# A change to a kernel

A Trainium2 kernel in Tile. Each change is traced through the code before it is run; then its result is given, and at the end why.

## The inputs

From the reference program:

~~~python
D_MODEL = 1024
BATCH = 1
SEQ = 512
DEPTH = 2
GRID_W = 64
CTX_LEN = 256
N_MOD = 6
FFN_HIDDEN = -(-8 * D_MODEL // (3 * 256)) * 256
NORM_EPS = 1e-6
FOURIER_WIDTH = D_MODEL // 2
FOURIER_GROUPS = 4
FOURIER_GROUP_DIM = FOURIER_WIDTH // FOURIER_GROUPS
SSD_HEAD_DIM = 64
SSD_INNER = 3 * D_MODEL // 2
SSD_HEADS = SSD_INNER // SSD_HEAD_DIM
SSD_GROUPS = 4
SSD_HEADS_PER_GROUP = SSD_HEADS // SSD_GROUPS
SSD_STATE = 128
SSD_CONV = 5
SSD_CHUNK = 128
SSD_XBC = SSD_INNER + 2 * SSD_GROUPS * SSD_STATE
DT_MIN = 0.001
DT_MAX = 0.1
EVEN_IN = FOURIER_WIDTH + SSD_INNER + SSD_XBC + 2 * SSD_HEADS
EVEN_SPLIT = [FOURIER_WIDTH, FOURIER_WIDTH + SSD_INNER, FOURIER_WIDTH + SSD_INNER + SSD_XBC]
EVEN_OUT = FOURIER_WIDTH + SSD_INNER
ATTN_HEADS = D_MODEL // 128
ATTN_QK_DIM = 64
ATTN_V_DIM = 2 * ATTN_QK_DIM
QK_WIDTH = ATTN_HEADS * 2 * ATTN_QK_DIM
ATTN_WIDTH = ATTN_HEADS * ATTN_V_DIM
ATTN_SCALE = ATTN_QK_DIM ** -0.5
Q_BLOCK = 128
ROPE_BASE = 10000.0
~~~

The reference program's inputs, by name, type and shape:

~~~text
x: float32 [1, 512, 1024]
c: float32 [1, 1024]
ctx: float32 [1, 256, 1024]
c_ctx: float32 [1024]
mod_w: float32 [2, 1024, 6144]
mod_b: float32 [2, 6144]
norm_g: float32 [2, 4, 1024]
ffn_w_gate: float32 [2, 1024, 2816]
ffn_w_up: float32 [2, 1024, 2816]
ffn_w_down: float32 [2, 2816, 1024]
ev_w_in: float32 [1, 1024, 4656]
ev_conv_w: float32 [1, 5, 2560]
ev_conv_b: float32 [1, 2560]
ev_dt_bias: float32 [1, 2, 24]
ev_a_log: float32 [1, 2, 24]
ev_d_skip: float32 [1, 2, 24]
ev_gnorm_g: float32 [1, 1536]
ev_w_out: float32 [1, 2048, 1024]
od_w_in: float32 [1, 1024, 4096]
od_lambda: float32 [1, 4, 64]
od_subln_g: float32 [1, 128]
od_conv_w: float32 [1, 31, 512]
od_conv_b: float32 [1, 512]
od_cnorm_g: float32 [1, 512]
od_cnorm_b: float32 [1, 512]
od_w_out: float32 [1, 1536, 1024]
~~~

## The kernel

This version passes the check below. Parts that the changes do not touch are left out, as marked.

~~~python
import math
from contextlib import ExitStack
import concourse.bass as bass
import concourse.tile as tile
from concourse import mybir
from concourse._compat import with_exitstack
F32 = mybir.dt.float32
F32R = mybir.dt.float32r
I32 = mybir.dt.int32
AF = mybir.ActivationFunctionType
ALU = mybir.AluOpType
AX = mybir.AxisListType
# ... lines 13 to 15 left out
SEQ = 512
CTX = 256
T = SEQ + CTX
KT = 8
NH = 22
EPS = 1e-6
GW = 384
# ... lines 23 to 48 left out
def backbone_kernel(ctx, tc, xt, vec, dtrow, dskip, lam, w_mod, w_gate, w_up, w_down, w_in0, w_out0, w_in1, w_out1,
                    consts, dft_c, dft_l, rope, out):
    nc = tc.nc
    def pool(es, name, bufs=1, space=None, side=None):
        kw = {}
        if space is not None:
            kw["space"] = space
        if space is not DRAM:
            kw["reuse_waits"] = "tile"
        if side is not None:
            kw["side"] = side
        return es.enter_context(tc.tile_pool(name=name, bufs=bufs, **kw))
    dram = pool(ctx, "dram", 1, DRAM)
    cst = pool(ctx, "cst")
    big = pool(ctx, "big")
# ... lines 64 to 81 left out
    def split(raw, hi, lo, eng=None):
        nc.scalar.copy(hi, raw)
        (eng or nc.vector).tensor_tensor(out=lo, in0=raw, in1=f32(hi), op=SUB)
    class Weights:
        def __init__(self, es, raw, n, pool_every=0, haste=0):
            self.haste = haste
            self.p = pool(es, "wp", side="right")
            self.raw_bufs, self.n, self.every, self.count = raw, n, pool_every, 0
        def raw(self, src, n=1024):
            r = self.p.tile([128, 1024], F32, tag="raw", name="raw", bufs=self.raw_bufs)
            self.last = nc.sync.dma_start(out=r[:, 0:n], in_=src).ins
            return r
        def unit(self, src):
            r = self.r = self.raw(src)
            w = self.p.tile([128, 2, 1024], F32R, tag="w", name="w", bufs=self.n)
            hi, lo = w[:, 0], w[:, 1]
            self.count += 1
            with tc.high_priority(offset=self.haste):
                split(r, hi, lo, nc.gpsimd if self.every and self.count % self.every == 0 else None)
            return hi, lo
    def mm3(parts, lhs, rhs, start, stop):
# ... lines 103 to 109 stand in the diff
        r = [(ps[:, LAT], LAT)]
        if nt == T:
            r.append((ps[:, CTXS], CTXS))
        return r
    def proj(dst, unit, xh, xl):
        hi, lo = unit
        hi = hi.rearrange("p (k m) -> p k m", k=KT)
        lo = lo.rearrange("p (k m) -> p k m", k=KT)
        for k in range(KT):
            mm3(dst, (hi[:, k, :], lo[:, k, :]), (xh[:, k, :], xl[:, k, :]), k == 0, k == KT - 1)
    def proj_blocks(ps, unit, xh, xl, nt):
        for b in BLK[:nt // 256]:
            proj([(ps[:, b], b)], unit, xh, xl)
    mod = cst.tile([128, 2, 2, 6, KT], F32, name="mod")
    silc = cst.tile([128, KT, 2], F32, name="silc")
    gate_g = cst.tile([128, 2, 2, 2, KT], F32, name="gate_g")
    in_g = cst.tile([128, 2, 2, 2, KT], F32, name="in_g")
    nc.scalar.activation(silc, vcol(V_C, 16).rearrange("p (k w) -> p k w", w=2), AF.Silu)
    def mod_done(l, w, j):
        if j in (1, 4):
            n = 0 if j == 1 else 2
            nc.vector.scalar_tensor_tensor(out=in_g[:, l, w, j // 3, :], in0=mod[:, l, w, j, :], scalar=1.0,
                                           in1=vcol(V_NORMG + l * 32 + n * 8, 8), op0=ADD, op1=MUL)
        if j in (2, 5):
# ... lines 134 to 147 stand in the diff
                if w == 0 and k == 0:
                    nc.vector.tensor_scalar(out=acc, in0=raw, scalar1=s, scalar2=None, op0=MUL)
                elif w == 0:
                    nc.vector.scalar_tensor_tensor(out=acc, in0=raw, scalar=s, in1=acc, op0=MUL, op1=ADD)
                elif k == 0:
                    nc.scalar.activation(acc, raw, AF.Identity, scale=s)
                else:
                    nc.scalar.activation(raw, raw, AF.Identity, scale=s)
                    nc.gpsimd.tensor_tensor(out=acc, in0=acc, in1=raw, op=ADD)
# ... lines 157 to 163 stand in the diff
            reds.append(red)
        yield
        yield
        for w, red in enumerate(reds):
            ps = psum1()
            nc.tensor.matmul(ps[:, 0:32], sel, red, start=True, stop=True)
            pk = modp.tile([128, KT, 4], F32, tag="mpk", name="mpk", bufs=2)
            nc.vector.tensor_tensor(out=pk, in0=ps[:, 0:32].rearrange("p (k q) -> p k q", q=4),
                                    in1=qmask.unsqueeze(1).to_broadcast([128, KT, 4]), op=MUL)
            m1 = modp.tile([128, KT], F32, tag="mm1", name="mm1", bufs=2)
            nc.vector.tensor_reduce(out=m1, in_=pk, axis=AX.X, op=ADD)
            nc.vector.tensor_tensor(out=mod[:, l, w, j, :], in0=m1, in1=vcol(V_MODB + l * 48 + j * 8, 8), op=ADD)
            mod_done(l, w, j)
        yield
    def chain(*gens):
        for g in gens:
            yield from g
    def step(gen, n=1):
        for _ in range(n):
            if next(gen, "end") == "end":
                return
    def step_after(gen, n, after):
        with ExitStack() as st:
            for i in after:
                st.enter_context(tc.issue_after(i))
            step(gen, n)
    def drain(gen):
        for _ in gen:
# ... lines 192 to 195 left out
    def rsqrt(y, src, count):
        n = src.shape[-1]
# ... lines 198 to 200 left out
        nc.vector.tensor_scalar(out=v, in0=src, scalar1=1.0 / count, scalar2=EPS, op0=MUL, op1=ADD)
# ... lines 202 to 212 left out
        ps = psum1()
# ... lines 214 to 232 left out
    def squares(src, sq=None):
        if sq is None:
            sq = nrm[0].tile([128, 6, 384], F32, tag="sq", name="sq", bufs=nrm[2])
            sq = sq.rearrange("p a b -> p (a b)")[:, 0:2048].rearrange("p (k t) -> p k t", k=KT)
        nc.scalar.activation(sq, src, AF.Square)
# ... lines 238 to 242 left out
    def both(f):
        f(nc.vector, 0, KV)
        f(nc.gpsimd, KV, KT)
    def scale_rows(t, src, r):
        both(lambda e, a, b: e.tensor_tensor(out=t[:, a:b], in0=src[:, a:b], in1=bk(r, b - a), op=MUL))
# ... lines 248 to 255 left out
    def affine2(t, xh, xl):
        act = nc.scalar.copy(xh[:, 0:4], t[:, 0:4])
        nc.vector.tensor_tensor(out=xl[:, 0:4], in0=t[:, 0:4], in1=f32(xh[:, 0:4]), op=SUB)
        nc.vector.tensor_copy(xh[:, 4:8], t[:, 4:8])
        dve = nc.vector.tensor_tensor(out=xl[:, 4:6], in0=t[:, 4:6], in1=f32(xh[:, 4:6]), op=SUB)
        pool_ = nc.gpsimd.tensor_tensor(out=xl[:, 6:8], in0=t[:, 6:8], in1=f32(xh[:, 6:8]), op=SUB)
        turned[:] = [dve.ins, act.ins, pool_.ins]
    def affine(t, l, w, half, xh, xl):
        affine1(t, l, w, half)
        affine2(t, xh, xl)
    def gate(t, src, g):
        nc.gpsimd.tensor_tensor(out=t[:, KV:KT], in0=src[:, KV:KT],
                                in1=g[:, KV:KT].unsqueeze(2).to_broadcast([128, KT - KV, 256]), op=MUL)
    def scale_both(t, src, g, r):
        for k in range(KV):
            nc.vector.scalar_tensor_tensor(out=t[:, k], in0=src[:, k], scalar=g[:, k:k + 1], in1=r, op0=MUL, op1=MUL)
        nc.gpsimd.tensor_tensor(out=t[:, KV:KT], in0=t[:, KV:KT], in1=bk(r, KT - KV), op=MUL)
    def shift_split(t, m, xh, xl):
        for k in range(KT):
            c = m[:, k:k + 1]
            if k in (2, 5):
                nc.vector.tensor_scalar(out=xh[:, k], in0=t[:, k], scalar1=c, scalar2=None, op0=ADD)
            else:
                act = nc.scalar.activation(xh[:, k], t[:, k], AF.Identity, bias=c)
            dve = nc.vector.scalar_tensor_tensor(out=xl[:, k], in0=t[:, k], scalar=c, in1=f32(xh[:, k]), op0=ADD,
                                                 op1=SUB)
        turned[:] = [dve.ins, act.ins]
# ... lines 283 to 287 left out
    class Turn:
        def __init__(self, o, h, l, half, xh, xl, nl=None, nhalf=None):
            self.o, self.h, self.l, self.half, self.xh, self.xl, self.nl, self.nhalf = o, h, l, half, xh, xl, nl, nhalf
        @hasty
        def r1(self, b):
# ... lines 293 to 295 left out
            gate(o, o, gate_g[:, self.l, b.start // SEQ, self.half])
        @hasty
        def r2(self, b, psum1):
            o, h = self.o[:, :, b], self.h[:, :, b]
            r = rstd(psum1, self.sq[b.start][:, 0:2], 1024)
            scale_both(o, o, gate_g[:, self.l, b.start // SEQ, self.half], r)
            both(lambda e, a, c: e.tensor_tensor(out=h[:, a:c], in0=h[:, a:c], in1=o[:, a:c], op=ADD))
        @hasty
        def q2(self, b):
            squares(self.h[:, :, b], self.o[:, :, b])
            gate(self.o[:, :, b], self.h[:, :, b], in_g[:, self.nl, b.start // SEQ, self.nhalf])
        @hasty
        def p1(self, b, psum1):
            o, h = self.o[:, :, b], self.h[:, :, b]
            scale_both(o, h, in_g[:, self.nl, b.start // SEQ, self.nhalf], rstd(psum1, o[:, 0:2], 1024))
        @hasty
        def p2(self, b, psum1=None):
            if psum1 is not None:
                self.p1(b, psum1)
            self.ready = getattr(self, "ready", []) + [b]
            shift_split(self.o[:, :, b], mod[:, self.nl, b.start // SEQ, 3 * self.nhalf], self.xh[:, :, b],
                        self.xl[:, :, b])
        def whole(self):
            for b in sorted(self.ready, key=lambda b: b.start == 256):
                nc.gpsimd.tensor_tensor(out=self.o[:, :, b], in0=f32(self.xh[:, :, b]), in1=f32(self.xl[:, :, b]),
                                        op=ADD)
            return self.o
# ... lines 323 to 332 left out
    def accumulate(psf, acc, units, ys, first, sls, ms=range(KT)):
        for m in ms:
            ps = psf()
            for i, (u, y) in enumerate(zip(units, ys)):
                mm3([(ps[:, s], s) for s in sls], (u[0][:, m * 128:(m + 1) * 128], u[1][:, m * 128:(m + 1) * 128]),
                    y, i == 0, i == len(units) - 1)
            s = slice(sls[0].start, sls[-1].stop)
            if first:
                nc.scalar.copy(acc[:, m, s], ps[:, s])
            else:
                nc.vector.tensor_tensor(out=acc[:, m, s], in0=acc[:, m, s], in1=ps[:, s], op=ADD)
    def accumulate1(psf, acc, units, ys, first, sls, ms=range(KT)):
        for m in ms:
            for s in sls:
                ps = psf()[:, 0:s.stop - s.start]
                for i, (u, y) in enumerate(zip(units, ys)):
                    mm3([(ps, s)], (u[0][:, m * 128:(m + 1) * 128], u[1][:, m * 128:(m + 1) * 128]),
                        y, i == 0, i == len(units) - 1)
                if first:
                    nc.scalar.copy(acc[:, m, s], ps)
                else:
                    nc.vector.tensor_tensor(out=acc[:, m, s], in0=acc[:, m, s], in1=ps, op=ADD)
    xh0 = big.tile([128, KT, T], F32R, tag="S0", name="xh0")
    xl0 = big.tile([128, KT, T], F32R, tag="S1", name="xl0")
# ... lines 357 to 372 left out
    with ExitStack() as es:
        tp = pool(es, "dtp")
        fp = pool(es, "fp")
        psp = pool(es, "ps", 1, PSUM)
        wts = Weights(es, 4, 4, 0, 0)
        modp = pool(es, "modp")
# ... lines 379 to 382 left out
        def psmm(i=None):
            if i is None:
# ... lines 385 to 392 left out
        def norm_x(b):
# ... lines 394 to 396 left out
            halves = [ps[:, 512:768], ps[:, 0:512]]
            st = rstd_stages(lambda: halves.pop(0), sq[:, 0:2], 1024)
# ... lines 399 to 404 left out
        def scaled(b):
            g = in_g[:, 0, b.start // SEQ, 0]
            for h in range(2):
                ks = slice(4 * h, 4 * h + 4)
# ... lines 409 to 416 left out
        def shifted(b):
            m = mod[:, 0, b.start // SEQ, 0]
# ... lines 419 to 426 left out
        def head_unit(k):
            hu.append(wts.unit(w_in0[k]))
            hraw.append(wts.r)
        def mod_raw(j, k):
            tag = ("mraw", "mraw", "mraw", "macc0", "macc1")[k % 5]
            raw = modp.tile([128, 1024], F32, tag=tag, name="mraw", bufs=3 if k % 5 < 3 else 1)
            return raw, nc.sync.dma_start(out=raw, in_=w_mod[0, j, k]).ins
        def mod_sum(mps, raw, k):
            for n in range(2):
                nc.tensor.matmul(mps[n][0:2, :], silc[:, k, :], raw[:, n * 512:(n + 1) * 512],
                                 start=(k == 0), stop=(k == KT - 1))
        def mod_turn(mps, j):
            mrow = np_.tile([2, 1024], F32, tag="mrow", name="mrow", bufs=1)
            mt = psmm(2)[:, 0:16].rearrange("p (k w) -> p k w", w=2)
            for i in range(2):
                (nc.vector.tensor_copy, nc.scalar.copy)[i](mrow[:, i * 512:(i + 1) * 512], mps[i][0:2, :])
                for q in range(4):
                    b = i * 4 + q
                    turn = nc.tensor.transpose(mt[:, b, :], mrow[:, b * 128:(b + 1) * 128], ident[0:2, 0:2]).ins
# ... lines 446 to 452 left out
        for k in range(KT):
            raw, lead = mod_raw(1, k)
            mod_sum(mps, raw, k)
# ... lines 456 to 460 left out
        es.enter_context(tc.issue_after(lead))
# ... lines 462 to 464 left out
        hps = [psmm() for _ in hu]
        scaled(BLK[0])
        mps = [psum1() for i in range(2)]
        raws = [mod_raw(0, k)[0] for k in range(KT)]
# ... lines 469 to 502 left out
        after = list(turned)
        modgen = chain(*[mod_vec(modp, psum1, 0, j, True, 3) for j in (2,)])
        rows = tp.tile([128, 2, 48], F32, name="rows")
# ... lines 506 to 508 left out
        def dt_stage():
            def t288(name, tag=None):
                return tp.tile([128, 6, 48], F32, tag=tag or name, name=name)
            dr = tp.tile([48, T], F32, tag="at", name="dr")
# ... lines 513 to 556 left out
            at = tp.tile([48, T], F32, tag="at", name="at")
# ... lines 558 to 569 left out
        def f_split(ps, head=None):
# ... lines 571 to 636 left out
    with ExitStack() as es:
        sp = pool(es, "ssd")
        psp = pool(es, "ps", 1, PSUM)
        wts = Weights(es, 3, 4, 3, 300)
# ... lines 641 to 644 left out
            return psp.tile([128, 512], F32, tag="mm", name="ps_mm", bufs=4)
        def psum1():
            return psp.tile([128, 512], F32, tag="s", name="ps_s", bufs=2)
        def z_block(b):
            us = []
            def item(c):
                if c == 0:
                    for i in range(2):
                        u = wts.unit(w_in0[UI_Z + 2 * b + i])
                        us.append([x.rearrange("p (k n) -> p k n", k=4) for x in u])
                zs = xp.tile([128, 256], F32, tag="zs", name="zs", bufs=2)
                ps = ps1()[:, 0:256]
                tok = slice(c * 128, c * 128 + 128)
                for k in range(KT):
                    u = us[k // 4]
                    mm3([(ps, slice(0, 256))], (xh0[:, k, tok], xl0[:, k, tok]),
# ... lines 661 to 668 left out
        def xbc_unit(G, i):
# ... lines 670 to 675 left out
            u = wts.unit(w_in0[UI_XBC + ti])
# ... lines 677 to 691 left out
        def xbc_tok(G, i, co):
            dst, q = (G.xtok, i) if i < 3 else (G.btok, 0)
            for h in range(2):
# ... lines 695 to 698 left out
                nc.scalar.copy(dst[:, h * 3:h * 3 + 3, q * 128:q * 128 + 128],
                               pt[:, 0:GW].rearrange("p (c n) -> p c n", c=3))
        def xbc_items(G):
            cos = []
            def item(i):
                if i < 5:
                    cos.append(xbc_unit(G, i))
# ... lines 706 to 712 left out
        def states(G, c, d, s_in):
            xe = sq_.tile([128, GW], F32, tag="xe", name="xe", bufs=2)
            for a in range(2):
                hs = slice(a * 192, a * 192 + 192)
# ... lines 717 to 721 left out
            if s_in is None:
                nc.scalar.copy(so, ps[:, 0:GW])
            else:
                for a in range(2):
                    hs = slice(a * 192, a * 192 + 192)
# ... lines 727 to 731 left out
        def decay(G, c, a):
            g = G.g
            r0 = (2 * g + a) * 6
            if a == 0:
                cl = slice(coff(c), coff(c) + 128)
# ... lines 737 to 759 left out
        def diag(G, c, a, ex):
            if a == 0:
                G.py = psp.tile([128, GW], F32, tag="y", name="ps_y", bufs=1)
            for h in range(3):
                hs = slice((a * 3 + h) * 64, (a * 3 + h) * 64 + 64)
                nc.tensor.matmul(G.py[:, hs], ex[:, h, :], G.xtok[:, c, hs], start=True, stop=True)
        def ssd_y(G, c, sf, sb):
            g = G.g
            cl = slice(coff(c), coff(c) + 128)
# ... lines 769 to 771 left out
            for d, s in ((0, sf), (1, sb)):
                if s is None:
# ... lines 774 to 777 left out
                for a in range(2):
                    hs = slice(a * 192, a * 192 + 192)
# ... lines 780 to 789 left out
            if c % 2 == 1:
                G.late.append(lambda: ssd_out(G, (c - 1, c)))
# ... lines 792 to 812 left out
        def ssd(G):
# ... lines 814 to 825 left out
            for c in (4, 5, 0, 1, 2, 3):
                sf = s
                s = states(G, c, 0, s) if c != 3 else None
                for a in range(2):
# ... lines 830 to 834 left out
                    if a == 1:
                        late.append(lambda c=c, sf=sf: ssd_y(G, c, sf, sbs[c]))
# ... lines 837 to 842 left out
        modp = pool(esm, "modp")
        modgen = chain(*[mod_vec(modp, psum1, 0, j, True, 3) for j in (3, 4)])
        groups = []
        for g in range(4):
            G = Group()
            G.g = g
            groups.append(G)
        def merge(a, b):
            r, ia, ib = [], 0, 0
            while ia < len(a) or ib < len(b):
                if ib == len(b) or (ia < len(a) and ia * len(b) <= ib * len(a)):
                    r.append(a[ia])
                    ia += 1
                else:
                    r.append(b[ib])
# ... lines 858 to 864 left out
        sq_ = pool(es, "ssq")
        zmap = {0: [2], 1: [3, 4], 2: [5]}
        state = {}
        def load_y(k):
            r = wts.raw(yd[k], n=T)
            j = 2 * (k % 4)
            h, lo = state["ys"][:, j, :], state["ys"][:, j + 1, :]
            split(r[:, 0:T], h, lo)
            return h, lo
        def out_group(ks_):
            units, ys = [], []
            def item(m):
                if m == 0:
                    for k in ks_:
                        units.append(wts.unit(w_out0[k]))
                        ys.append(load_y(k))
                accumulate1(ps1, state["acc"], units, ys, ks_[0] == 0, [LAT, CTXS], [m])
            return [(0.5 * len(ks_), 0, lambda m=m: item(m)) for m in range(KT)]
        last = []
        def last_out(b, m):
            ys4 = state["ys"].rearrange("p (k a) t -> p k a t", a=2)
            if not last:
                last.extend(wts.unit(w_out0[k]) for k in range(13, 16))
            if m == 0:
                split(state["y3"][:, :, b], ys4[:, 1:4, 0, b], ys4[:, 1:4, 1, b])
            accumulate1(ps1, state["acc"], last, [(ys4[:, j, 0], ys4[:, j, 1]) for j in range(1, 4)], False, [b], [m])
        for g in range(4):
# ... lines 892 to 895 left out
            else:
                state["acc"] = big.tile([128, KT, T], F32, tag="S0", name="acc")
                state["ys"] = big.tile([128, KT, T], F32R, tag="S1", name="ys")
                esx.close()
                cp = nrm[0] = pool(es, "cp", side="right")
                state["h"] = cp.tile([128, KT, 256], F32, name="h_c")
                nc.sync.dma_start(out=state["h"], in_=xt[:, :, BLK[2]])
                turnc = Turn(state["acc"], Shift(state["h"], SEQ), 0, 0, None, None, 0, 1)
# ... lines 904 to 906 left out
                fills.append((0.1, 11, lambda: turnc.r1(BLK[2])))
# ... lines 908 to 913 left out
            done, spent, i = 0, 0, 0.0
            for i, _ in enumerate(ssd(groups[g])):
                at = 0.5 * (i + 1) if i < 5 else i - 2.5
                while done < len(fills) and spent < total * (at + FILL_LEAD) / 15.5 and fills[done][1] <= i:
                    spent += fills[done][0]
                    fills[done][2]()
                    done += 1
            for f in fills[done:]:
# ... lines 922 to 927 left out
    acc = state["acc"]
# ... lines 929 to 933 left out
    xh = big2.tile([128, KT, T], F32R, tag="F0", name="xh")
    xl = big2.tile([128, KT, T], F32R, tag="F1", name="xl")
    turn0 = Turn(acc, res, 0, 0, xh, xl, 0, 1)
    def pre0(psum1, head):
# ... lines 938 to 951 left out
            nc.scalar.dma_start(out=rd[:, :, blk], in_=res[:, :, blk])
        head(b)
        return t.whole()
    def spare0():
        tq = big2.tile([128, KT, T], F32R, tag="R", name="tq")
        q = [tq[:, i:i + 2].rearrange("p a (b t) -> p (a b) t", b=2) for i in range(0, KT, 2)]
        return (q[0], q[1]), (q[2], q[3])
    class Quarters:
        def __init__(self, es, raw_bufs, n):
            self.p, self.raw_bufs, self.n = pool(es, "wp", side="right"), raw_bufs, n
        def raw(self, src):
# ... lines 963 to 975 stand in the diff
            return t
    def column(u, m):
        return [w[:, m % 4 * 128:m % 4 * 128 + 128] for w in u[m // 4]]
    def strassen_inputs(t, xh, xl, nt, hid, spare):
        n = nt // 2
        h0, h1 = slice(0, n), slice(n, nt)
        lo, hi = slice(0, 4), slice(4, 8)
        def sub_(a, b, out):
            nc.vector.tensor_tensor(out=out, in0=a, in1=b, op=SUB)
        def flat(s):
            return hid[:, s:s + 2].rearrange("p a t -> p (a t)")[:, 0:4 * n].rearrange("p (k t) -> p k t", k=4)
        b11, b12, b21, b22 = t[:, lo, h0], t[:, lo, h1], t[:, hi, h0], t[:, hi, h1]
        sub_(b12, b11, b11)
        sub_(b22, b12, b12)
        sub_(b22, b11, b22)
        sub_(b21, b22, b21)
        ops = dict(B11=(xh[:, lo, h0], xl[:, lo, h0]), B21=(xh[:, hi, h0], xl[:, hi, h0]),
                   B22=(xh[:, hi, h1], xl[:, hi, h1]), T1=(xh[:, lo, h1], xl[:, lo, h1]), T2=spare[0], T3=spare[1],
                   T4=(flat(4), flat(6)))
        for name, src in (("T2", b22), ("T1", b11), ("T3", b12), ("T4", b21)):
            split(src, *ops[name])
        return ops
    def ffn(l, xh, xl, nt, pre, extra, post, spare):
        with ExitStack() as es:
            hp = nrm[0] = pool(es, "hp")
# ... lines 1001 to 1008 stand in the diff
                return psp.tile([128, 512], F32, tag="mm", name="ps_mm", bufs=6)
            def psum1():
                return psp.tile([128, 512], F32, tag="s", name="ps_s", bufs=2)
            def temps():
                return hp.tile([128, 6, 384], F32, tag="sq", name="temps", bufs=1)
            def rows(bs):
                r = [(bs[0], LAT)]
                if len(bs) > 1:
                    r.append((bs[1][:, 0:256], CTXS))
                return r
            def whole(parts_, u):
                for k in range(KT):
                    mm3(parts_, column(u, k), (xh[:, k, :], xl[:, k, :]), k == 0, k == KT - 1)
            todo = [(w, 2 * i + j) for i in range(NH // 2) for w in (0, 1) for j in range(2)]
            if nu == 3:
                todo[1], todo[2] = todo[2], todo[1]
            hu = [wts.unit((w_gate, w_up)[w][l, i]) for w, i in todo[:nu]]
            hps = {wi: [bank() for _ in range(nt // 512 + (nt > 512))] for wi in todo[:nu]}
            def head(b):
                for u, bs in zip(hu, hps.values()):
# ... lines 1029 to 1052 stand in the diff
                s2 = wts.temp(s1, a11, SUB)
                us2 = wts.quarter(s2)
                u12 = wts.quarter(a12)
                us1 = wts.quarter(s1)
# ... lines 1057 to 1073 stand in the diff
                        e = nc.gpsimd if (j, s) == (1, h1) else nc.vector
                        e.tensor_tensor(out=sg[:, j, s], in0=a, in1=b, op=ADD)
                        a = sg[:, j, s]
                    nc.scalar.activation(sg[:, j, s], a, AF.Silu)
                def up_part(j, s, a, b=None):
                    e = nc.gpsimd if (j, s) == (1, h1) else nc.vector
                    if b is not None:
                        c = temp()
                        e.tensor_tensor(out=c, in0=a, in1=b, op=ADD)
# ... lines 1083 to 1088 stand in the diff
                                bs = hps[w, i + j]
                            else:
                                bs = [bank() for _ in range(nt // 512 + (nt > 512))]
                                whole(rows(bs), wts.unit(mat[l, i + j]))
# ... lines 1093 to 1104 stand in the diff
                        ps = bank()[:, 0:s.stop - s.start]
                        for i, (u, y) in enumerate(zip(units, ys)):
                            mm3([(ps, s)], column(u, m), y, i == 0, i == len(units) - 1)
                        if first:
                            nc.scalar.copy(acc[:, m, s], ps)
# ... lines 1110 to 1132 stand in the diff
        xl2 = big2.tile([128, KT, T], F32R, tag="F1", name="xl2")
        res = big2.tile([128, KT, T], F32, tag="R", name="res0")
        for blk in BLK:
            nc.scalar.dma_start(out=res[:, :, blk], in_=rd[:, :, blk])
        t = turns[1] = Turn(acc, res, 0, 1, xh2, xl2, 1, 0)
        a, b, c = BLK
        accb(a)
        t.r1(a)
        accb(b)
        t.r2(a, psum1)
        t.r1(b)
        t.q2(a)
# ... lines 1145 to 1151 left out
    ffn(0, xh, xl, T, pre0, extra0, post0, spare0)
    turn1 = turns[1]
    xh2, xl2 = turn1.xh, turn1.xl
    with ExitStack() as es:
        lp = nrm[0] = pool(es, "lp")
# ... lines 1157 to 1159 left out
        psp = pool(es, "ps", 1, PSUM)
        wts = Weights(es, 2, 3, 3, 0)
        def ps1():
            return psp.tile([128, 512], F32, tag="mm", name="ps_mm", bufs=2)
        def ps2():
            return psp.tile([128, 512], F32, tag="at", name="ps_at", bufs=2)
        rt = lp2.tile([128, 2, SEQ], F32, name="rt")
# ... lines 1167 to 1178 left out
        ysl = big.tile([128, 12, SEQ], F32R, tag="S1", name="ysl")
        slots = list(range(4))
        def tile_y(k):
            j = slots.pop(0)
            yk[k] = (ysl[:, 2 * j, :], ysl[:, 2 * j + 1, :], j)
            return yk[k][:2]
        def take_y(k):
            if k >= 8:
                split(cvs[k - 8], *tile_y(k))
            hi, lo, j = yk.pop(k)
            return hi, lo, j
        def glu(i):
            pa, pg = ps1(), ps1()
            for p, w in ((pa, UO_U + i), (pg, UO_U + 4 + i)):
                proj([(p, LAT)], wts.unit(w_in1[w]), xh2, xl2)
            return glu_gate(pa, pg)
        def glu_gate(pa, pg):
            sg = lp2.tile([128, SEQ], F32, tag="rs", name="sg", bufs=1)
            nc.scalar.activation(sg, pg, AF.Sigmoid)
            vp = lp2.tile([128, SEQ + 30], F32, tag="vp", name="vp", bufs=2)
            nc.gpsimd.memset(vp[:, 0:15], 0.0)
            nc.gpsimd.memset(vp[:, 527:542], 0.0)
            nc.vector.tensor_tensor(out=vp[:, 15:527], in0=sg, in1=pa, op=MUL)
            return vp
        def conv(i, vp, js):
            cv = cvs[i]
            for j in js:
                if j == 0:
                    nc.scalar.activation(cv, vp[:, 0:SEQ], AF.Identity, scale=vcol(V_CW31 + i * 31),
                                         bias=vcol(V_CB31 + i))
                elif i in POOLED:
                    t = sx[:, (i * 31 + j) % 8, :]
                    c = vcol(V_CW31 + i * 31 + j)
                    if j % 8 < 4:
                        nc.scalar.activation(t, vp[:, j:j + SEQ], AF.Identity, scale=c)
                    else:
                        nc.gpsimd.tensor_tensor(out=t, in0=vp[:, j:j + SEQ], in1=c.to_broadcast([128, SEQ]), op=MUL)
                    nc.gpsimd.tensor_tensor(out=cv, in0=cv, in1=t, op=ADD)
                else:
                    nc.vector.scalar_tensor_tensor(out=cv, in0=vp[:, j:j + SEQ], scalar=vcol(V_CW31 + i * 31 + j),
                                                   in1=cv, op0=MUL, op1=ADD)
        def colsum(ts, tag):
            a = lp2.tile([128, SEQ], F32, tag=tag, name="ca", bufs=1)
            b = lp.tile([128, SEQ], F32, tag="sq", name="cb", bufs=1)
# ... lines 1223 to 1226 left out
        def conf_mean():
# ... lines 1228 to 1230 left out
            mean = lp2.tile([128, SEQ], F32, tag="rs", name="mean", bufs=1)
            nc.scalar.mul(mean, ps, 1.0 / 512)
            sqs = []
            for i in range(4):
                nc.gpsimd.tensor_tensor(out=cvs[i], in0=cvs[i], in1=mean, op=SUB)
                q = lp2.tile([128, SEQ], F32, tag=("vp", "vp", "kr", "kr")[i], name="cq", bufs=2)
                nc.scalar.activation(q, cvs[i], AF.Square)
                sqs.append(q)
# ... lines 1239 to 1245 left out
        def out_group(ks_, sl=LAT):
            units = [wts.unit(w_out1[k]) for k in ks_]
            ys = [take_y(k) for k in ks_]
            accumulate1(ps1, acc3, units, [y[:2] for y in ys], first[0], [sl])
            slots.extend(y[2] for y in ys)
            first[0] = False
        shuf = [(i + 16) % 32 for i in range(32)]
        def rotate(ps, c):
            s = lp2.tile([128, SEQ], F32, tag="rs", name="rs", bufs=1)
# ... lines 1255 to 1259 left out
        HF = [slice(0, 64), slice(64, 128)]
        class Head:
            pass
        def head_q(H, ps=None):
            if ps is None:
                ps = ps1()
                proj([(ps, LAT)], wts.unit(w_in1[UO_Q + H.h]), xh2, xl2)
            qr = lp2.tile([128, T], F32, tag="kr", name="qr", bufs=2)[:, LAT]
            rotate(ps, qr)
            H.qa = [ysl[:, 10 + H.h % 2, :], lp.tile([128, SEQ], F32R, tag="qa", name="qa", bufs=2)]
# ... lines 1270 to 1274 left out
        def head_k(H):
            pl, pc = ps1(), ps1()[:, 0:256]
            proj([(pl, LAT), (pc, CTXS)], wts.unit(w_in1[UO_K + H.h]), xh2, xl2)
# ... lines 1278 to 1285 left out
        def head_v(H):
            pl, pc = ps1(), ps1()[:, 0:256]
            proj([(pl, LAT), (pc, CTXS)], wts.unit(w_in1[UO_V + H.h]), xh2, xl2)
# ... lines 1289 to 1293 left out
            for a in range(2):
                pv = ps1()[:, 0:GW]
                for c in range(3):
                    cl = slice((3 * a + c) * 128, (3 * a + c) * 128 + 128)
                    nc.tensor.transpose(pv[:, c * 128:c * 128 + 128], vt[:, cl], ident)
                sl = slice(a * GW, a * GW + GW)
                split(pv, H.vh[:, sl], H.vl[:, sl])
        def scores(H, qb):
            qsl = slice(qb * 128, qb * 128 + 128)
            H.p, sms = [], []
            for c in range(2):
                pS = psp.tile([128, T], F32, tag="S", name="ps_S", bufs=2)
                for sl in (LAT, CTXS):
                    nc.tensor.matmul(pS[:, sl], H.qa[c][:, qsl], H.ks[c][:, sl], start=True, stop=False)
                for sl in (LAT, CTXS):
                    nc.tensor.matmul(pS[:, sl], H.qb[HF[c], qsl], H.ks[c][HF[c], sl], start=False, stop=True)
# ... lines 1310 to 1316 left out
                H.p.append(p)
                sms.append(sm)
# ... lines 1319 to 1324 left out
        def turn_w(H, qb, p0):
# ... lines 1326 to 1328 left out
            dst = slice(qb % 2 * 128, qb % 2 * 128 + 128)
            for a in range(2):
                pw = ps2()[:, 0:GW]
                for c in range(3):
                    cl = slice((3 * a + c) * 128, (3 * a + c) * 128 + 128)
                    nc.tensor.transpose(pw[:, c * 128:c * 128 + 128], p0[:, cl], ident)
                split(pw.rearrange("p (c n) -> p c n", c=3), H.wh[:, 3 * a:3 * a + 3, dst],
                      H.wl[:, 3 * a:3 * a + 3, dst])
        def mix_v(H, qp):
            po = ps2()[:, 0:256]
            for c in range(6):
                cl = slice(c * 128, c * 128 + 128)
                mm3([(po, slice(0, 256))], (H.vh[:, cl], H.vl[:, cl]), (H.wh[:, c, :], H.wl[:, c, :]),
                    c == 0, c == 5)
            if qp == 0:
                H.od = lp.tile([128, SEQ], F32, tag="od", name="od", bufs=1)
            nc.scalar.copy(H.od[:, qp * 256:qp * 256 + 256], po)
        def sub_norm(H, sl):
            sq = lp.tile([128, SEQ], F32, tag="sq", name="sq", bufs=1)[:, 0:sl.stop - sl.start]
            od = H.od[:, sl]
# ... lines 1349 to 1351 left out
            def rest():
# ... lines 1353 to 1358 left out
                split(od, yk[H.h][0][:, sl], yk[H.h][1][:, sl])
            later.append(rest)
        hs = []
        for h in range(8):
            H = Head()
            H.h = h
            hs.append(H)
        hu = [wts.unit(w_in1[k]) for k in (UO_U, UO_U + 4, UO_Q)]
        hps = [ps1(), ps1(), ps2()]
        def head1(b):
            for u, p in zip(hu, hps):
# ... lines 1370 to 1377 left out
        sx = big.tile([128, 12, SEQ], F32, tag="S0", name="sx")
# ... lines 1379 to 1381 left out
        vps = [glu_gate(hps[0], hps[1])]
        head_q(hs[0], hps[2])
        head_k(hs[0])
        head_v(hs[0])
        extra = {0: [lambda: vps.append(glu(1))], 1: [lambda: vps.append(glu(2))], 2: [lambda: vps.append(glu(3))], 4: [lambda: out_group((0, 1))], 5: [lambda: out_group((2, 3))]}
# ... lines 1387 to 1395 left out
        for h in range(7):
            H = hs[h]
            fills = [lambda: head_k(hs[h + 1]), lambda: head_q(hs[h + 1]), lambda: head_v(hs[h + 1])]
            fills += extra.get(h, [])
            n, done = len(fills), 0
            for qb in range(4):
                p0 = scores(H, qb)
                for q, n_ in zip(taps, (4, 4)):
                    for _ in range(n_):
                        if q and q[0][0] < len(vps):
                            conv(q[0][0], vps[q[0][0]], [q[0][1]])
                            q.pop(0)
                while done < n and done < (qb + 1) * n / 4:
                    fills[done]()
                    done += 1
                flush()
                late.append(lambda H=H, qb=qb, p0=p0: turn_w(H, qb, p0))
                if qb % 2 == 1:
                    late.append(lambda H=H, qp=qb // 2: mix_v(H, qp))
                    if qb == 3:
                        late.append(lambda H=H: sub_norm(H, LAT))
# ... lines 1417 to 1422 left out
        lp3 = pool(es, "lp3")
# ... lines 1424 to 1428 left out
        for j, blk in enumerate((a, b)):
            for i in range(4):
                cvy[j, 8 + i] = (xh3[:, 4 * j + i, CTXS], xl3[:, 4 * j + i, CTXS])
                split(cvs[i][:, blk], *cvy[j, 8 + i])
# ... lines 1433 to 1436 left out
        def out_half(units, ks_, j):
            ys = [cvy[j, k] if k > 7 else tuple(y[:, (a, b)[j]] for y in yk[k][:2]) for k in ks_]
# ... lines 1439 to 1447 left out
        def units(ks_):
# ... lines 1449 to 1474 left out
        with tc.high_priority(offset=400):
            sub_norm(H, b)
        out_half(units((8, 9)), (8, 9), 1)
        with tc.high_priority(offset=400):
# ... lines 1479 to 1540 left out
def _layout(inputs):
# ... lines 1542 to 1545 left out
    def units(w):
# ... lines 1547 to 1582 left out
def kernel(**inputs):
# ... lines 1584 to 1591 left out
    for name in _INS:
        a = _np.ascontiguousarray(data[name])
        arrays[f"in_{name}_dram"] = a
        args.append(nc.dram_tensor(f"in_{name}_dram", a.shape, _mybir.dt.from_np(a.dtype), kind="ExternalInput").ap())
    for i, (shape, dtype) in enumerate(_OUTS):
        dt = _mybir.dt.from_np(_np.dtype(dtype))
        args.append(nc.dram_tensor(f"out_{i}_dram", shape, dt, kind="ExternalOutput").ap())
# ... lines 1599 to 1603 left out
~~~

## The check

Each version is built for the chip and then run in the instruction-level simulator with its race detector on. The run must end, and the outputs must be finite and agree with the reference within bounds. A version can fail by a data race, a semaphore race, a deadlock, NaN or inf, wrong values, a read of memory that it has not written, or a refusal by the build. The simulator fills memory that was never written with NaN and refuses most reads of bytes that still belong to an earlier tile. Tile gives a tile its slot at its first write; tiles of one tag take their slots in the order in which the code first writes them, while other ready work may be reordered; a deadlock over slots is found when the kernel is built.

## Change 1, to the kernel above

~~~diff
--- before.py
+++ after.py
@@ -103,7 +103,8 @@
         (lh, ll), (rh, rl) = lhs, rhs
         for i, (a, b) in enumerate(((lh, rh), (lh, rl), (ll, rh))):
             for dst, sl in parts:
-                nc.tensor.matmul(dst, a, b[:, sl], start=(start and i == 0), stop=(stop and i == 2))
+                last = nc.tensor.matmul(dst, a, b[:, sl], start=(start and i == 0), stop=(stop and i == 2))
+        return last.ins
     LAT, CTXS, ALL = slice(0, SEQ), slice(SEQ, T), slice(0, T)
     BLK = [slice(0, 256), slice(256, 512), slice(512, 768)]
     def parts(ps, nt=T):
@@ -134,14 +135,10 @@
             n = 1 if j == 2 else 3
             nc.vector.tensor_tensor(out=gate_g[:, l, w, j // 3, :], in0=mod[:, l, w, j, :],
                                     in1=vcol(V_NORMG + l * 32 + n * 8, 8), op=MUL)
-    def mod_vec(modp, psum1, l, j, both, nb=3, raws=None):
-        def raw_tile():
-            if raws is None:
-                return modp.tile([128, 1024], F32, tag="mraw", name="mraw", bufs=nb)
-            return raws.p.tile([128, 1024], F32, tag="raw", name="mraw", bufs=raws.raw_bufs)
+    def mod_vec(modp, psum1, l, j, both, nb=3):
         accs = [modp.tile([128, 1024], F32, tag="macc%d" % w, name="macc", bufs=1) for w in range(2 if both else 1)]
         for k in range(KT):
-            raw = raw_tile()
+            raw = modp.tile([128, 1024], F32, tag="mraw", name="mraw", bufs=nb)
             nc.sync.dma_start(out=raw, in_=w_mod[l, j, k])
             for w, acc in enumerate(accs):
                 s = silc[:, k, w:w + 1]
@@ -157,7 +154,7 @@
             yield
         reds = []
         for w, acc in enumerate(accs):
-            tr = raw_tile()
+            tr = modp.tile([128, 1024], F32, tag="mraw", name="mtr", bufs=nb)
             nc.vector.transpose(out=tr, in_=acc)
             red = modp.tile([128, 32], F32, tag="mred", name="mred", bufs=2)
             nc.vector.tensor_reduce(out=red, in_=tr.rearrange("p (b i) -> p b i", i=32), axis=AX.X, op=ADD)
@@ -963,13 +960,18 @@
             r = self.p.tile([128, 1024], F32, tag="raw", name="raw", bufs=self.raw_bufs)
             nc.sync.dma_start(out=r, in_=src)
             return r
-        def quarter(self, r):
-            w = self.p.tile([128, 2, 512], F32R, tag="w", name="w", bufs=self.n)
+        def quarter(self, r, spare=None):
+            if spare is None:
+                w = self.p.tile([128, 2, 512], F32R, tag="w", name="w", bufs=self.n)
+            else:
+                w = spare.tile([128, 1024], F32R, tag="mraw", name="w", bufs=2)
+                w = w.rearrange("p (a n) -> p a n", a=2)
             split(r, w[:, 0], w[:, 1])
             return w[:, 0], w[:, 1]
+        def halves(self, r, spare=None):
+            return [self.quarter(r[:, i * 512:i * 512 + 512], spare) for i in range(2)]
         def unit(self, src):
-            r = self.raw(src)
-            return [self.quarter(r[:, i * 512:i * 512 + 512]) for i in range(2)]
+            return self.halves(self.raw(src))
         def temp(self, a, b, op):
             t = self.p.tile([128, 512], F32, tag="t", name="wt", bufs=3)
             nc.gpsimd.tensor_tensor(out=t, in0=a, in1=b, op=op)
@@ -1001,8 +1003,8 @@
             nrm[1] = 256
             modp = pool(es, "modp") if l == 0 else None
             psp = pool(es, "ps", 1, PSUM)
-            nu = 3 if nt == T else 6
-            wts = Quarters(es, (4, 3)[l], (8, 12)[l])
+            nu = 3 if nt == T else 5
+            wts = Quarters(es, 4, (6, 10)[l])
             n = nt // 2
             h0, h1 = slice(0, n), slice(n, nt)
             def bank():
@@ -1029,24 +1031,39 @@
                     p = bs[0][:, b] if b.start < SEQ else bs[1][:, 0:256]
                     whole([(p, b)], u)
             t = pre(psum1, head)
+            if nt == SEQ:
+                for w, i in todo[nu:nu + nu % 2]:
+                    hps[w, i] = [bank()]
+                    whole(rows(hps[w, i]), wts.unit((w_gate, w_up)[w][l, i]))
             hid = big.tile([128, KT, T], F32R, tag="S1", name="hid")
             after = list(turned)
-            gen = extra(wts, modp, psum1)
+            gen = extra(modp, psum1)
             tmp = temps()
             turn = [0]
             def temp():
                 turn[0] += 1
                 return tmp[:, turn[0] % 6, 0:n]
             ops = {}
+            def background():
+                step_after(gen, 1, after)
             def product(u, name):
                 ps = bank()[:, 0:n]
                 xh_, xl_ = ops[name]
                 for k in range(4):
-                    mm3([(ps, slice(0, n))], [w[:, k * 128:k * 128 + 128] for w in u], (xh_[:, k, :], xl_[:, k, :]),
-                        k == 0, k == 3)
+                    at = mm3([(ps, slice(0, n))], [w[:, k * 128:k * 128 + 128] for w in u],
+                             (xh_[:, k, :], xl_[:, k, :]), k == 0, k == 3)
+                after[:] = [at]
                 return ps
-            def strassen(w, i, done):
-                ra, rb = wts.raw(w[l, i]), wts.raw(w[l, i + 1])
+            ahead = [wi for i in range(2, NH, 2) for wi in ((0, i), (2, i - 2), (1, i)) if wi not in hps]
+            ahead.remove((2, NH - 4))
+            ahead += [(2, NH - 4), (2, NH - 2)]
+            loads = []
+            def load_next():
+                if ahead:
+                    w, i = ahead.pop(0)
+                    loads.append([wts.raw((w_gate, w_up, w_down)[w][l, i + j]) for j in range(2)])
+            def strassen(i, done):
+                ra, rb = loads.pop(0)
                 a11, a12, a21, a22 = ra[:, 0:512], ra[:, 512:1024], rb[:, 0:512], rb[:, 512:1024]
                 s1 = wts.temp(a21, a22, ADD)
                 u11 = wts.quarter(a11)
@@ -1057,17 +1074,21 @@
                 us3 = wts.quarter(wts.temp(a11, a21, SUB))
                 us4 = wts.quarter(wts.temp(a12, s2, SUB))
                 u22 = wts.quarter(a22)
+                load_next()
                 v1, v5, x, y, z = (temp() for _ in range(5))
                 nc.scalar.copy(v1, product(u11, "B11"))
                 nc.vector.tensor_tensor(out=x, in0=v1, in1=product(us2, "T2"), op=ADD)
                 done(0, h0, v1, product(u12, "B21"))
+                background()
                 nc.scalar.copy(v5, product(us1, "T1"))
                 nc.gpsimd.tensor_tensor(out=z, in0=x, in1=v5, op=ADD)
                 nc.vector.tensor_tensor(out=y, in0=x, in1=product(us3, "T3"), op=ADD)
+                background()
                 done(1, h1, y, v5)
                 done(0, h1, z, product(us4, "B22"))
+                background()
                 done(1, h0, y, product(u22, "T4"))
-            def gate_up(i):
+            def hidden(i, between):
                 sg = hp.tile([128, 2, nt], F32, tag="sg", name="sg", bufs=1)
                 def gate_part(j, s, a, b=None):
                     if b is not None:
@@ -1083,6 +1104,8 @@
                         a = c
                     e.tensor_tensor(out=sg[:, j, s], in0=sg[:, j, s], in1=a, op=MUL)
                 for w, mat, part in ((0, w_gate, gate_part), (1, w_up, up_part)):
+                    if w:
+                        between()
                     if (w, i) in hps or i == 0:
                         for j in range(2):
                             if (w, i + j) in hps:
@@ -1093,12 +1116,10 @@
                             for p, s in rows(bs):
                                 part(j, s, p)
                     else:
-                        strassen(mat, i, part)
-                    step_after(gen, 4, after)
-                ys = [[hid[:, 4 * (i == NH - 2) + 2 * j + p, 0:nt] for p in range(2)] for j in range(2)]
+                        strassen(i, part)
+                    background()
                 for j in range(2):
-                    split(sg[:, j], *ys[j])
-                return ys
+                    split(sg[:, j], *y_parts(i + j))
             def down(acc, units, ys, first, sls):
                 for m in range(KT):
                     for s in sls:
@@ -1110,23 +1131,29 @@
                         else:
                             nc.vector.tensor_tensor(out=acc[:, m, s], in0=acc[:, m, s], in1=ps, op=ADD)
             sls = [h0, h1] if nt == T else [LAT]
-            kept = [[], []]
-            for i in range(0, NH, 2):
-                ys = gate_up(i)
-                if i == 0:
-                    ops.update(strassen_inputs(t, xh, xl, nt, hid, spare()))
-                    acc = big.tile([128, KT, T], F32, tag="S0", name="facc")
-                units = [wts.unit(w_down[l, i + j]) for j in range(2)]
-                if i < NH - 4:
-                    down(acc, units, ys, i == 0, sls)
-                else:
-                    kept[0] += units
-                    kept[1] += ys
+            def y_parts(i):
+                k = 4 * (i >= NH - 2) + 2 * (i % 2)
+                return hid[:, k, 0:nt], hid[:, k + 1, 0:nt]
+            def down_pair(i):
+                units = [wts.halves(r) for r in loads.pop(0)]
+                load_next()
+                down(acc, units, [y_parts(i), y_parts(i + 1)], i == 0, sls)
+            hidden(0, lambda: None)
+            load_next()
+            ops.update(strassen_inputs(t, xh, xl, nt, hid, spare()))
+            acc = big.tile([128, KT, T], F32, tag="S0", name="facc")
+            for i in range(2, NH, 2):
+                hidden(i, lambda: down_pair(i - 2) if i < NH - 2 else None)
+            last = []
+            for j in range(2):
+                ra, rb = loads.pop(0)
+                last += [wts.halves(ra), wts.halves(rb, modp if j else None)]
+                load_next()
+            kept = [y_parts(i) for i in range(NH - 4, NH)]
             drain(gen)
-            post(acc, psum1, lambda b: down(acc, kept[0], kept[1], False, [b]))
-    def extra0(wts, modp, psum1):
-        return chain(mod_vec(modp, psum1, 0, 5, True, raws=wts),
-                     *[mod_vec(modp, psum1, 1, j, j < 2, raws=wts) for j in range(6)])
+            post(acc, psum1, lambda b: down(acc, last, kept, False, [b]))
+    def extra0(modp, psum1):
+        return chain(mod_vec(modp, psum1, 0, 5, True, 2), *[mod_vec(modp, psum1, 1, j, j < 2, 2) for j in range(6)])
     turns = {}
     def post0(acc, psum1, accb):
         xh2 = big2.tile([128, KT, T], F32R, tag="F0", name="xh2")
~~~

### Trace

1. Hunks in order.
 - `mm3` names its last matmul and returns `last.ins`.
 - `mod_vec` drops `raws`; `raw` and `tr` are always `modp` tiles, tag "mraw", `bufs=nb`.
 - `Quarters`: `quarter` may place its tile in `spare` under tag "mraw", `bufs=2`; `halves` is new.
 - `ffn`: `nu` 6 to 5 for layer 1; raw bufs (4,3) to 4; "w" bufs (8,12) to (6,10).
 - One extra unit follows `pre` in layer 1; `extra` loses an argument.
 - `background`, `ahead`, `loads` and `load_next` are new; `strassen` takes its raws from `loads`.
 - `gate_up` becomes `hidden(i, between)`; `down` of pair i-2 runs between gate and up of pair i; the last two pairs go to `last`.
 - `extra0` passes nb=2.

2. `mm3`: does the new local clash with the outer `last = []`? An assignment in `mm3` makes it local there. Every printed caller passes a non-empty parts list, so it is bound. `.ins` is taken from engine calls already (`nc.tensor.transpose(...).ins`).

3. `mod_vec` callers: the two printed ones outside `ffn` pass `0, j, True, 3`, positional, and `extra0` passes 2. Inside `ffn`, "mraw" therefore has bufs 2 at each use, the `quarter` spare included. Each raw is read by its own k step, and each `tr` by its own reduce, so two slots rotate without a held tile. The in-place `nc.scalar.activation(raw, raw, ...)` still precedes the gpsimd add on the same tile.

4. Load order in layer 0. `todo[:3]` after the swap is (0,0),(1,0),(0,1), so `hps` has no i≥2 key. `ahead` is (0,2),(2,0),(1,2),(0,4),(2,2),(1,4),... At i=20 the list gives (0,20),(2,18),(1,20); (2,18) is removed, then (2,18),(2,20) are appended.
 - `hidden(0)` pops nothing; `load_next()` puts (0,2).
 - i=2: gate pops (0,2), loads (2,0); `down_pair(0)` pops (2,0), loads (1,2); up pops (1,2), loads (0,4). All match.
 - i=10: the same pattern, (0,10),(2,8),(1,10), next (0,12).
 - i=20: gate pops (0,20), loads (1,20); `between` does nothing; up pops (1,20), loads (2,18).
 - `last`: j=0 pops (2,18), loads (2,20); j=1 pops (2,20); `ahead` is empty and `if ahead` guards it.

5. Load order in layer 1. `todo[:5]` is (0,0),(0,1),(1,0),(1,1),(0,2); the loop `todo[nu:nu + nu % 2]` adds `todo[5]`, which is (0,3). `ahead` drops (0,2), so it begins (2,0),(1,2),(0,4). First load is (2,0). In i=2 the gate is served by `hps` for both j; `down_pair(0)` pops (2,0), loads (1,2); up pops it, loads (0,4). From there as in step 4.

6. Does the added unit read whole `xh`,`xl`? It stands after `t = pre(...)` and before `strassen_inputs`, which is what overwrites `xh[:, lo, h1]`. `whole(rows(...))` covers `LAT`, 512 columns, one bank. "mm" has 6 banks: five held, this is the sixth; with "s" at 2 that is eight. `head` zips with `hu`, so the extra key cannot enter it. In layer 0, (1,1) is still computed within `hidden(0)`, also before `strassen_inputs`.

7. `hid` rows. `y_parts(0..1)` gives 0 to 3; `y_parts(18)`, `(19)` give rows 0 and 2 with their partners; `y_parts(20)`, `(21)` give 4 and 6. T4 lies in `flat(4)`, `flat(6)`, rows 4 to 7. Are they overwritten early? Those rows are written only by the split ending `hidden(20)`, traced after the up product on "T4". Rows 0 to 3 of pair i-2 are read by `down_pair(i - 2)` at `if w: between()`, before the split that ends `hidden(i)`. Pair 18 survives since i=20 writes elsewhere. `kept` therefore pairs with `last` in order 18,19,20,21.

8. `acc`, tag "S0": `t` is last read in `strassen_inputs`, and `facc` is first written in `down_pair(0)` by `nc.scalar.copy` with `first` true (i == 0). Every later pair adds. Total pairs: 0 to 16 by `down_pair`, 18 and 20 by `post`; eleven in all, none twice.

9. Slots of "w", layer 0, 6. `hu` takes 3×2=6, exactly. Strassen writes seven quarters before its products in code order; can the seventh, `u22`, block? It needs `u11`'s slot, freed by `product(u11, "B11")`, which needs only `u11`, a bank and `ops`. That product does not depend on `u22`, and ready work may be scheduled past it. `down` takes four in all. Layer 1: `hu` takes 5×2=10, exactly; the extra unit waits for `head` matmuls already traced. "t" has 3 for 4 temps; the first, `s1`, dies at `us1`, before the fourth is needed.

10. Slots of "raw", 4: a popped pair plus the prefetched pair is four. The next `load_next` comes after the splits and temps that read the older pair, and those need "w" and "t" slots, as in step 9. No cycle.

11. `last`, layer 0: pair 18 takes 4 "w", unit 20 takes 2, unit 21 takes 2 "mraw"; 6 and 2, all held through `post`. Then `drain(gen)` follows: would a leftover `mod_vec` need "mraw" while both are held? Yields per `mod_vec`: 8+2+1=11; seven of them make 77. Backgrounds: `hidden(0)` 2, then ten pairs × 2 × (3+1) = 80; together 82. The generator's work ends at the 77th, within `hidden(20)`, before `last` is written. Drain finds nothing, so all `mod` values for layer 1 precede `post0`. Layer 1 has `modp` None, so `last` uses 8 of 10 "w".

12. `background`: `after[:] = [at]` ties the generator's PE matmul behind the last product matmul, already traced, which cannot depend on it. This edge only orders one queue; data waits remain Tile's.

13. The narrower question of operands: the spare tile is F32R [128,1024], viewed as two 512 halves; ScalarE writes hi, VectorE lo, both in SBUF, read by TensorE. The Trainium skill (SBUF) lets all engines read and these two write. Both halves are fully written by `split` before the first matmul.

14. Space, layer 0: "w" loses 2×4096 bytes, "mraw" adds 2×4096; equal. Layer 1: raw adds 4096, "w" loses 8192. No growth in total.

15. `extra(modp, psum1)`: the `ffn(1, ...)` call and its `extra` are in left-out lines; the printed lines do not decide that argument count, and no diff line touches it.

16. Weighing: no fault followed to a failure. The riskiest new access is the "mraw" weights held across `drain(gen)`; the count 82 against 77 from `background()` closes it. The remaining doubt is the unseen layer 1 `extra` and slot packing at exact counts. Forecast: the version should pass.

Verdict before the run: it passes the check (chance of passing: 86 in 100).

### Result

The version passed the check.

## Why change 1 passed

A near version deadlocked:

~~~text
DeadlockException: Deadlock detected!
Tile w_12291 (needed by I-12292, InstTensorCopy from kernel.py::83) is waiting for a slot of tag 'w' (without tag= or offset=, a tile's tag is its name) of pool 'wp' (bufs=6); all of that tag's slots are held by w_11978, w_11981, w_11984, w_11987, w_12285, w_12288.
Tile ps_mm_12387 (needed by I-12388, InstMatmult from kernel.py::106) is waiting for a slot of tag 'mm' of pool 'ps' (bufs=6); all of that tag's slots are held by ps_mm_12303, ps_mm_12317, ps_mm_12331, ps_mm_12345, ps_mm_12359, ps_mm_12373.
If the tiles on a line above must be live at the same time, raise bufs= for their tag or give some of them another tag.
[cut]
~~~

From that version to this one (the hunks that bear on the fault; 5 others are left out):

~~~diff
--- before.py
+++ after.py
@@ -960,10 +961,14 @@
             nc.sync.dma_start(out=r, in_=src)
             return r
-        def quarter(self, r):
-            w = self.p.tile([128, 2, 512], F32R, tag="w", name="w", bufs=self.n)
+        def quarter(self, r, spare=None):
+            if spare is None:
+                w = self.p.tile([128, 2, 512], F32R, tag="w", name="w", bufs=self.n)
+            else:
+                w = spare.tile([128, 1024], F32R, tag="mraw", name="w", bufs=2)
+                w = w.rearrange("p (a n) -> p a n", a=2)
             split(r, w[:, 0], w[:, 1])
             return w[:, 0], w[:, 1]
-        def halves(self, r):
-            return [self.quarter(r[:, i * 512:i * 512 + 512]) for i in range(2)]
+        def halves(self, r, spare=None):
+            return [self.quarter(r[:, i * 512:i * 512 + 512], spare) for i in range(2)]
         def unit(self, src):
             return self.halves(self.raw(src))
@@ -1042,8 +1051,11 @@
                 xh_, xl_ = ops[name]
                 for k in range(4):
-                    mm3([(ps, slice(0, n))], [w[:, k * 128:k * 128 + 128] for w in u], (xh_[:, k, :], xl_[:, k, :]),
-                        k == 0, k == 3)
+                    at = mm3([(ps, slice(0, n))], [w[:, k * 128:k * 128 + 128] for w in u],
+                             (xh_[:, k, :], xl_[:, k, :]), k == 0, k == 3)
+                after[:] = [at]
                 return ps
-            ahead = [(w, i) for i in range(0, NH, 2) for w in range(3) if w == 2 or i and (w, i) not in hps]
+            ahead = [wi for i in range(2, NH, 2) for wi in ((0, i), (2, i - 2), (1, i)) if wi not in hps]
+            ahead.remove((2, NH - 4))
+            ahead += [(2, NH - 4), (2, NH - 2)]
             loads = []
             def load_next():
@@ -1120,20 +1132,25 @@
                             nc.vector.tensor_tensor(out=acc[:, m, s], in0=acc[:, m, s], in1=ps, op=ADD)
             sls = [h0, h1] if nt == T else [LAT]
-            kept = [[], []]
-            for i in range(0, NH, 2):
-                ys = gate_up(i)
-                if i == 0:
-                    load_next()
-                    ops.update(strassen_inputs(t, xh, xl, nt, hid, spare()))
-                    acc = big.tile([128, KT, T], F32, tag="S0", name="facc")
+            def y_parts(i):
+                k = 4 * (i >= NH - 2) + 2 * (i % 2)
+                return hid[:, k, 0:nt], hid[:, k + 1, 0:nt]
+            def down_pair(i):
                 units = [wts.halves(r) for r in loads.pop(0)]
                 load_next()
-                if i < NH - 4:
-                    down(acc, units, ys, i == 0, sls)
-                else:
-                    kept[0] += units
-                    kept[1] += ys
+                down(acc, units, [y_parts(i), y_parts(i + 1)], i == 0, sls)
+            hidden(0, lambda: None)
+            load_next()
+            ops.update(strassen_inputs(t, xh, xl, nt, hid, spare()))
+            acc = big.tile([128, KT, T], F32, tag="S0", name="facc")
+            for i in range(2, NH, 2):
+                hidden(i, lambda: down_pair(i - 2) if i < NH - 2 else None)
+            last = []
+            for j in range(2):
+                ra, rb = loads.pop(0)
+                last += [wts.halves(ra), wts.halves(rb, modp if j else None)]
+                load_next()
+            kept = [y_parts(i) for i in range(NH - 4, NH)]
             drain(gen)
-            post(acc, psum1, lambda b: down(acc, kept[0], kept[1], False, [b]))
+            post(acc, psum1, lambda b: down(acc, last, kept, False, [b]))
     def extra0(modp, psum1):
         return chain(mod_vec(modp, psum1, 0, 5, True, 2), *[mod_vec(modp, psum1, 1, j, j < 2, 2) for j in range(6)])
~~~

It could most easily break at the end of layer 0. The last two `w_down` pairs become four units, eight quarter tiles, all read by `down(acc, last, kept, False, [b])` inside `post`, while tag "w" has 6 slots.

The line that keeps it right is `last += [wts.halves(ra), wts.halves(rb, modp if j else None)]`. Pair 18 takes four "w" slots, unit 20 two, and unit 21 goes to `modp`, tag "mraw", with two slots. `drain(gen)` then needs no "mraw" slot: 82 calls of `background()` exceed the 77 yields, so the generator's work is over.

The near version kept both pairs in "w" through `kept[0] += units`. Its message fits: w_11978, w_11981, w_11984 and w_11987 are likely pair 18, w_12285 and w_12288 the first unit of pair 20, and w_12291 the seventh quarter. The bank tiles ps_mm_12303 to ps_mm_12373 lie 14 ids apart, which fits one tile, twelve matmuls over four units and one add. All six banks thus likely wait on the missing weights.

The kernel before change 1 also kept eight quarters, but had 8 "w" slots in layer 0.

The deciding rule, from code and message: tiles live together must not outnumber their tag's slots. The deadlock arose while building, so nothing reached a chip.

The trace in hindsight. The forecast was right. Step 11 decided it: it placed the eight held quarters as 6 in "w" and 2 in "mraw", and showed by 82 against 77 that the generator no longer competes for "mraw". Recounted: `ahead` order in both layers, seven quarters per `strassen`, eleven pairs, and the byte changes in step 14. Step 9 rested on ready work being scheduled past `u22`, and the build's success settles that for these slot counts. Step 15 left the layer 1 `extra` call open because its lines are not printed; the pass settles that the call works. The pass settles nothing about the chip.

To carry over. When a change cuts a tag's slots while weights are held for a late consumer, count every tile live at that consumer against the slots, and check that a borrowed tag's earlier user has finished by then.
